# A change to a kernel

A Trainium2 kernel in Tile. Each change is traced through the code before it is run; then its result is given, and at the end why.

## The inputs

From the reference program:

~~~python
D_MODEL = 1024
BATCH = 1
SEQ = 256
DEPTH = 2
HEAD_DIM = 64
ROPE_THETA = 10000.0
A_Q_HEADS = 8
A_KV_HEADS = 2
A_WINDOW = 128
A_BLOCK = 128
B_Q_HEADS = 8
B_Q_RANK = 256
B_IDX_HEADS = 8
B_IDX_DIM = HEAD_DIM
B_TOPK_MAX = 256
B_QBLOCK = 128
C_HEADS = 16
C_BLOCK = 256
C_TOPK = 3
C_QCHUNK = 16
D_FF = 4 * D_MODEL
N_EVEN = (DEPTH + 1) // 2
N_ODD = DEPTH // 2
DN_ALPHA = (2 * DEPTH) ** 0.25
DN_BETA = (8 * DEPTH) ** -0.25
LN_EPS = 1e-5
RMS_EPS = 1e-6
AB_WIDTHS = (A_Q_HEADS * HEAD_DIM, A_KV_HEADS * HEAD_DIM, A_KV_HEADS * HEAD_DIM,
             B_Q_RANK, HEAD_DIM, HEAD_DIM, B_IDX_DIM, B_IDX_HEADS)
AB_IN_WIDTH = sum(AB_WIDTHS)
AB_MIX_WIDTH = (A_Q_HEADS + B_Q_HEADS) * HEAD_DIM
C_WIDTH = C_HEADS * HEAD_DIM
kernel_name = "hybrid_swa_dsa_moba_deepnorm_adaln"
_drawn_inputs = setup_inputs
def setup_inputs(seed: int = 0) -> dict:
    key = jax.random.key(seed)
    ks = jax.random.split(key, 20)
    f32 = jnp.float32
    n = lambda k, shp, s: jax.random.normal(k, shp, f32) * s
    D = D_MODEL
    return {
        "x": n(ks[0], (BATCH, SEQ, D), 1.0),
        "c": n(ks[1], (BATCH, D), 1.0),
        "positions": jnp.broadcast_to(jnp.arange(SEQ, dtype=jnp.int32)[None, :], (BATCH, SEQ)),
        "ab_w_in": n(ks[2], (N_EVEN, D, AB_IN_WIDTH), D ** -0.5),
        "ab_q_norm": 1.0 + n(ks[3], (N_EVEN, B_Q_RANK), 0.02),
        "ab_w_uq": n(ks[4], (N_EVEN, B_Q_RANK, B_Q_HEADS * HEAD_DIM), B_Q_RANK ** -0.5),
        "ab_w_uiq": n(ks[5], (N_EVEN, B_Q_RANK, B_IDX_HEADS * B_IDX_DIM), B_Q_RANK ** -0.5),
        "ab_sinks": n(ks[6], (N_EVEN, A_Q_HEADS), 1.0),
        "ab_w_out": n(ks[7], (N_EVEN, AB_MIX_WIDTH, D), AB_MIX_WIDTH ** -0.5 * DN_BETA),
        "c_w_in": n(ks[8], (N_ODD, D, 3 * C_WIDTH), D ** -0.5),
        "c_w_out": n(ks[9], (N_ODD, C_WIDTH, D), C_WIDTH ** -0.5 * DN_BETA),
        "ada_w": n(ks[10], (DEPTH, 2, D, 3 * D), 0.1 * D ** -0.5),
        "ada_b": n(ks[11], (DEPTH, 2, 3 * D), 0.02),
        "ln_g": 1.0 + n(ks[12], (DEPTH, 2, D), 0.02),
        "ln_b": n(ks[13], (DEPTH, 2, D), 0.02),
        "mlp_w1": n(ks[14], (DEPTH, D, D_FF), D ** -0.5),
        "mlp_w2": n(ks[15], (DEPTH, D_FF, D), D_FF ** -0.5 * DN_BETA),
    }
def setup_inputs(seed=0):
    import zlib
    import numpy as np
    out = dict(_drawn_inputs(seed))
    spreads = {}
    factors = {'ab_q_norm': 8.0, 'ab_sinks': 8.0}
    for name, (base, spread) in spreads.items():
        noise = np.random.default_rng([zlib.crc32(name.encode()), seed]).standard_normal(out[name].shape)
        drawn = base * np.exp(spread * noise) if base else spread * noise
        out[name] = __import__('jax').numpy.asarray(drawn.astype(out[name].dtype))
    for name, factor in factors.items():
        out[name] = (out[name] * factor).astype(out[name].dtype)
    return out
~~~

## The kernel

This version passes the check below. Parts that the changes do not touch are left out, as marked.

~~~python
import math
from contextlib import ExitStack, contextmanager
import numpy as np
import concourse.bass as bass
import concourse.mybir as mybir
import concourse.tile as tile
from concourse._compat import with_exitstack
from concourse.masks import make_identity
F32 = mybir.dt.float32
BF16 = mybir.dt.bfloat16
F32R = mybir.dt.float32r
I32 = mybir.dt.int32
AF = mybir.ActivationFunctionType
ALU = mybir.AluOpType
P = 128
D = 1024
KT = 8
NB = 2
HD = 64
ALPHA = 4 ** 0.25
LN_EPS = 1e-5
RMS_EPS = 1e-6
NEG = -1e38
SENT = -2e38
BIG = 3e38
NTOP = 64
IW_SCALE = 8 ** -0.5 * 64 ** -0.5
S_ADAB, S_LNG, S_LNB, S_QN, S_SINK, S_INV, S_C, S_END = 0, 96, 128, 160, 162, 170, 202, 210
NRAW = 4
NSPLIT = 6
SPLITS_LATER, ADA_LATER, ROWS_LATER = 200, 300, 0
LATER = {("ci", 0, 0): -1000, ("ci", 0, 1): -1000, ("w2", 0, 15, 0): -300, ("w2", 0, 15, 1): -300, ("co", 1, 1): -300, ("wo", 2, 0): 400, ("ada", 1, 6): 600, ("ada", 1, 7): 600, "cM1": 30, "cO011": -300, "cO100": 100, "wO000": 60, "wO100": 120, "wO101": 60, "wO110": -40, "wY10": -80}
BEHIND = {("w1", 0, 1, 0): "moments0", ("w1", 0, 1, 1): "norm0", ("w2", 0, 0, 0): "norm0",
          **{("ci", j, part): "norm" for j in (2, 3) for part in range(2)}}
X_STEPS = ({8: 4, 9: 4}, 13), ({i: 1 for i in range(3, 11)}, 12)
DIRECT = {("ada", 0, 8): "wh", ("ada", 0, 9): "wh", ("ada", 0, 10): "wl", ("ada", 0, 11): "wl", ("ada", 1, 0): "wh", ("ada", 1, 1): "wl"}
BESIDE = {"a0": [2, 2, 2, 2], "a1": [2, 2, 2, 2], "b0": [2, 2, 0, 0], "b1": [1, 1, 1, 1], "c10": [3, 1, 1, 1]}
def cw_parts(value, bits, count):
    parts, rest = [], value
    for _ in range(count):
        e = math.floor(math.log2(abs(rest)))
        q = 2.0 ** (e - bits + 1)
        c = math.floor(rest / q) * q
        parts.append(c)
        rest -= c
    return parts
@with_exitstack
def trunk(ctx: ExitStack, tc, c, x, pos, small, ln, ada, w_g, w_g1, w_uq, w_out, c_in, c_out, w1, w2, out):
    nc = tc.nc
    const = ctx.enter_context(tc.tile_pool(name="const", bufs=1))
    wp = ctx.enter_context(tc.tile_pool(name="wp", bufs=NRAW))
    sp = ctx.enter_context(tc.tile_pool(name="sp", bufs=NSPLIT))
    hp = ctx.enter_context(tc.tile_pool(name="hp", bufs=1))
    work = ctx.enter_context(tc.tile_pool(name="work", bufs=1))
    psum = ctx.enter_context(tc.tile_pool(name="psum", bufs=1, space=bass.MemoryType.PSUM))
    def pa(name):
        return psum.tile([P, 512], F32, name=name, tag="a", bufs=2)
    def pb(name):
        return psum.tile([P, 512], F32, name=name, tag="b", bufs=2)
    def pc(name):
        return psum.tile([P, 512], F32, name=name, tag="c", bufs=2)
    def pd(name):
        return psum.tile([P, 512], F32, name=name, tag="d", bufs=2)
    def col(shape, name, bufs=4, dtype=F32):
        return work.tile(shape, dtype, name=name, tag=name, bufs=bufs)
    def by_tensor(key):
        return key[0] == "ada" and (key[1] == 0 and key[2] >= 8 or key[1] == 1 and key[2] < 6)
    @contextmanager
    def later(n):
        if not n:
            yield
            return
        at = tc.cur_priority
        tc.cur_priority = at + n
        yield
        tc.cur_priority = at + (tc.cur_priority - at - n)
    def ada_ss(i):
        return [("ada", i, k) for k in range(8)]
    def ada_g(i):
        return [("ada", i, 8 + j) for j in range(4)]
    plan = [tuple(int(n) if n.isdigit() else n for n in key.split("_")) for key in (
        "g_0 g1_0 ada_0_2 ada_0_3 g_1 g1_1 ada_0_4 ada_0_5 g_2 g1_2 ada_0_6 ada_0_7 g_3 g1_3 "
        "uq ada_0_8 ada_0_9 ada_0_10 ada_0_11 ada_1_0 ada_1_1 wo_0 ada_1_2 wo_1 ada_1_3 ada_1_4 "
        "ada_1_5 wo_2 wo_3 ada_1_6 ada_1_7"
    ).split()]
    def mlp_plan(l, more, room):
        more, p = list(more), [("w1", l, 0)]
        for i in range(16):
            p += [("w1", l, j) for j in {13: (14, 15), 14: ()}.get(i, (i + 1,)) if j < 16] + [("w2", l, i)]
            take = room[i]
            p += more[:take]
            more = more[take:]
        assert not more
        return p
    plan += mlp_plan(0, ada_g(1) + ada_ss(2) + ada_g(2) + ada_ss(3)[:6], [0, 0] + 6 * [2] + 2 * [1] + 4 * [2] + [0, 0])
    plan += [("ci", j) for j in range(8)] + ada_ss(3)[6:7] + [("ci", 8), ("ci", 9)] + ada_ss(3)[7:] + [("ci", 10), ("ci", 11)]
    plan += [("co", j) for j in range(4)]
    plan += mlp_plan(1, ada_g(3), [0, 0] + 4 * [1] + 10 * [0])
    place = {key: i for i, key in enumerate(plan)}
    source = {"ada": lambda i, o: ada[i, o], "g": lambda k: w_g[k], "g1": lambda k: w_g1[k], "uq": lambda: w_uq,
              "wo": lambda j: w_out[j], "ci": lambda j: c_in[j], "co": lambda j: c_out[j],
              "w1": lambda l, i: w1[l, i], "w2": lambda l, i: w2[l, i]}
    firsts = []
    raw, parts, state = {}, {}, {"next": 0, "taken": 0, "half": 0, "critical": None, "rows": None, "copied": None, "columns": None}
    def direct():
        return sum(key[0] in ("g", "g1") or key in DIRECT for key in plan[state["taken"]:state["next"] + 1])
    def fill():
        while state["next"] < len(plan) and state["next"] < state["taken"] + NRAW + direct():
            key = plan[state["next"]]
            src = source[key[0]](*key[1:])
            if key[0] in ("g", "g1"):
                cuts, tag = ((0, 712, 1424), "wl") if key[0] == "g" else ((0, 1024), "wh")
                parts[key] = []
                for lo, hi in zip(cuts, cuts[1:]):
                    t = sp.tile([P, 1024], F32, name="w_" + key[0], tag=tag)[:, :hi - lo]
                    nc.sync.dma_start(t, src[:, lo:hi])
                    parts[key].append(t)
                state["next"] += 1
                if key == ("g1", 0):
                    load_early(1)
                continue
            if key in DIRECT:
                parts[key] = [sp.tile([P, 1024], F32, name="w_ada", tag=DIRECT[key]) for _ in range(2)]
                for j, t in enumerate(parts[key]):
                    nc.sync.dma_start(t, src[:, j * D:(j + 1) * D])
                state["next"] += 1
                continue
            t = wp.tile([P, 2048], F32, name="w_" + "_".join(map(str, key)), tag="w")
            if key[:2] == ("ada", 0) and key[2] < 8:
                for j in range(2):
                    nc.sync.dma_start(t[:, j * D:(j + 1) * D], src[:, j * D:(j + 1) * D])
            else:
                nc.sync.dma_start(t[:, :src.shape[1]], src)
            raw[key] = t
            state["next"] += 1
    def split(dh, dl, src, eng=nc.vector):
        state["cast"] = nc.scalar.copy(dh, src)
        return eng.tensor_sub(dl, src, dh.bitcast(F32))
    def take():
        key = plan[state["taken"]]
        w = raw.get(key)
        if key in DIRECT:
            ada_rows(key, parts[key])
        elif w is None:
            pass
        elif key[0] == "uq":
            parts[key] = [w[:, :1024], w[:, 1024:]]
        elif by_tensor(key):
            with later(ROWS_LATER):
                ada_rows(key, [w[:, :D], w[:, D:]])
        elif key[0] == "ada":
            j = state["half"]
            with later(LATER.get(key, ADA_LATER)):
                state["half"] = ada_product(key, j, w[:, j * D:(j + 1) * D])
            if state["half"]:
                return
        else:
            cuts = (0, 1024, 2048)
            parts[key] = []
            for part, (lo, hi) in enumerate(zip(cuts, cuts[1:])):
                if key in (("w1", 0, 0), ("w1", 1, 0), ("w2", 0, 15)):
                    wh, wl = (work.tile([P, 1024], F32R, name=n, tag="q4", bufs=5) for n in ("wh", "wl"))
                elif key in (("wo", 0), ("co", 0)):
                    if lo == 0:
                        wide = [t.rearrange("p k q -> p (k q)") for t in new_hT()]
                    wh, wl = wide[0][:, lo:hi], wide[1][:, lo:hi]
                elif key == ("ci", 0):
                    if lo == 0:
                        wh, wl = (work.tile([P, 1040], F32R, name=n, tag="vv", bufs=2)[:, :1024] for n in ("wh", "wl"))
                    else:
                        wh = sp.tile([P, 1024], F32R, name="wh", tag="wh")
                        wl = work.tile([P, 6, 256], F32R, name="wl", tag="keys").rearrange("p a k -> p (a k)")[:, :1024]
                else:
                    wh = sp.tile([P, 1024], F32R, name="wh", tag="wh")[:, :hi - lo]
                    wl = sp.tile([P, 1024], F32R, name="wl", tag="wl")[:, :hi - lo]
                half = (*key, part)
                with later(LATER.get(half, SPLITS_LATER)):
                    state["split"] = split(wh, wl, w[:, lo:hi], nc.gpsimd if key[0] == "wo" else nc.vector)
                    behind(BEHIND.get(half), state["split"])
                if key[0] == "wo":
                    behind("exp", state["cast"])
                if half == ("w2", 0, 15, 1):
                    state["early"] = state["cast"]
                if key in (("ci", 0), ("ci", 1)):
                    firsts.append((state["cast"], state["split"]))
                parts[key].append((wh, wl))
        state["taken"] += 1
        fill()
    def beside(count=1):
        while count > 0 and state["taken"] < len(plan):
            key = plan[state["taken"]]
            if key[0] != "ada" and key not in [("wo", j) for j in range(4)]:
                break
            count -= (key[0] == "ada") * (1 + by_tensor(key))
            take()
    def need(key):
        while place[key] >= state["taken"]:
            take()
        if by_tensor(key):
            ada_columns()
            ada_end()
        return parts.get(key)
    def ahead(count):
        while count and state["taken"] < len(plan):
            if plan[state["taken"]][0] != "ada":
                count -= 1
            take()
    def mm3(ps, a, b, start, stop):
        return [nc.tensor.matmul(ps, a[0], b[0], start=start, stop=False),
                nc.tensor.matmul(ps, a[0], b[1], start=False, stop=False),
                nc.tensor.matmul(ps, a[1], b[0], start=False, stop=stop)]
    crow = work.tile([1, 1040], F32, name="crow", tag="vv", bufs=2)[:, :D]
    nc.sync.dma_start(crow, c)
    sm = const.tile([P, S_END], F32, name="sm")
    nc.sync.dma_start(sm, small)
    posi = const.tile([P, NB], I32, name="posi")
    nc.sync.dma_start(posi, pos)
    early = {}
    def load_early(k):
        for j in range(2):
            early[k, j] = work.tile([P, D], F32, name="early", tag="q4", bufs=5)
            nc.sync.dma_start(early[k, j], ada[0, k, :, j * D:(j + 1) * D])
    xt = []
    for b in range(NB):
        t = const.tile([P, D], F32, name=f"x{b}")
# ... lines 226 to 229 left out
    ones = work.tile([1, 1040], F32, name="ones", tag="vv", bufs=2)[:, :P]
    nc.gpsimd.memset(ones, 1.0)
    cB = const.tile([P, D], F32, name="cB")
# ... lines 233 to 236 left out
    cT = const.tile([P, KT], F32, name="cT")
    nc.scalar.activation(cT, sm[:, S_C:S_C + KT], AF.Silu)
    ident = const.tile([P, P], F32, name="ident")
    make_identity(nc, ident)
    four = const.tile([P, 1], F32, name="four")
    nc.vector.tensor_reduce(out=four, in_=ident[:, ::32], op=ALU.add, axis=mybir.AxisListType.X)
    identb = const.tile([P, P], BF16, name="identb")
    nc.gpsimd.tensor_copy(identb, ident)
    mA = const.tile([P, 256], F32, name="mA")
    mC = const.tile([P, 256], F32, name="mC")
# ... lines 247 to 254 left out
    sel = const.tile([24, KT, P], BF16, name="sel")
# ... lines 256 to 259 left out
    mhalf = const.tile([P, 1], F32, name="mhalf")
    nc.gpsimd.memset(mhalf, -0.5)
    def rsqrt(dst, src):
        state["pow"] = nc.gpsimd.tensor_tensor(out=dst, in0=src, in1=mhalf, op=ALU.pow)
    nsink = const.tile([P, 8], F32, name="nsink")
    nc.gpsimd.tensor_scalar(nsink, sm[:, S_SINK:S_SINK + 8], -1.0, None, op0=ALU.mult)
    mods = [const.tile([P, 24], F32, name=f"mod{i}") for i in range(4)]
    facA = [const.tile([P, KT], F32, name=f"facA{i}") for i in range(4)]
    facB = [const.tile([P, KT], F32, name=f"facB{i}") for i in range(4)]
    def ada_bias(key, j):
        _, i, o = key
        ch = o + 8 * j if o < 8 else 2 * o + j
        return mods[i][:, ch:ch + 1], sm[:, S_ADAB + 24 * i + ch:S_ADAB + 24 * i + ch + 1]
    def ada_product(key, j, w):
        junk = work.tile([P, D], BF16, name="junk", tag="junk", bufs=1)
        m, bias = ada_bias(key, j)
        state[key, j] = nc.vector.tensor_tensor_reduce(out=junk, in0=w, in1=cB, scale=1.0, scalar=bias,
                                                       op0=ALU.mult, op1=ALU.add, accum_out=m)
        if key[0] == "ada" and key[1:] in ((1, 6), (1, 7)):
            lates.append(state[key, j])
        if j == 1:
            ada_factors(key)
        return 1 - j
    lates = []
    def behind(what, m):
        if what in state:
            tc.add_manual_dep(m.ins, state[what].ins.name, mybir.DependencyInfo(
                mybir.DependencyClass.NoSync, mybir.DependencyReason.DATA))
    def in_turn(m):
        behind("turn", m)
        state["turn"] = m
    def ada_rows(key, w):
        ada_columns()
        ps = pa("ps_ada")
        for k in range(KT):
            g = slice(32 * (k % 4), 32 * (k % 4 + 1))
            in_turn(nc.tensor.matmul(ps[g, :256], cT[:, k:k + 1].to_broadcast([P, 32]),
                                     w[k // 4][:, 256 * (k % 4):256 * (k % 4 + 1)], start=k < 4, stop=k >= 4))
        state["rows"] = key, ps
    def ada_copy():
        ada_end()
        if state["rows"] is None:
            return
        (key, ps), state["rows"] = state["rows"], None
        rows = work.tile([P, 512], F32, name="adarows", tag="r2", bufs=8)[:, :256]
        behind("exp", nc.scalar.copy(rows, ps[:, :256]))
        state["copied"] = key, ps, rows
    def ada_columns():
        ada_end()
        ada_copy()
        if state["copied"] is None:
            return
        (key, ps, rows), state["copied"] = state["copied"], None
        for j in range(2):
            in_turn(nc.tensor.matmul(ps[:, 256 + j:257 + j], rows[:, j * P:(j + 1) * P], four, start=True, stop=True))
        state["columns"] = key, ps
    def ada_end():
        if state["columns"] is None:
            return
        (key, ps), state["columns"] = state["columns"], None
        _, i, o = key
        a, z, step = (o, o + 9, 8) if o < 8 else (2 * o, 2 * o + 2, 1)
        behind("least", nc.vector.tensor_add(mods[i][:, a:z:step], ps[:, 256:258],
                                             sm[:, S_ADAB + 24 * i + a:S_ADAB + 24 * i + z:step]))
        ada_factors(key)
# ... lines 325 to 341 left out
    def row_bcast(cols, name):
# ... lines 343 to 351 left out
        rows = work.tile([24, P], BF16, name="bcrows", tag="bcrows", bufs=2)
        nc.scalar.copy(rows, ps[:24, :P])
        r = const.tile([P, D], F32, name=name, tag=name, bufs=1)
# ... lines 355 to 360 left out
    def gate_row(i):
        need(("ada", i, 11))
        gc = col([P, KT], "gcol", 2)
        nc.vector.tensor_scalar_add(gc, mods[i][:, 16:24], 1.0)
        return row_bcast(gc, "gateB")
    def ln_rows(i):
        t = [const.tile([P, D], F32, name=n, tag=n, bufs=1) for n in ("lngB", "lnbB")]
        for j in range(2):
            nc.sync.dma_start(t[j], ln[j, i:i + 1].to_broadcast([P, D]))
        return t
    def new_hT():
        return [hp.tile([P, KT, 256], F32R, name=n, tag=n) for n in ("hTh", "hTl")]
    def modulate(src, b, i, hT):
        for h in range(2):
# ... lines 375 to 378 left out
            t = work.tile([P, 4, P], F32, name="h32", tag="r2", bufs=8)
# ... lines 380 to 389 left out
    def project(ps, hT, b, pieces, n=512):
        per = KT // 4
        for k in range(KT):
            wh, wl = need(pieces[k // 4])[k // per % 2]
            s = slice((k % per) * n, (k % per + 1) * n)
            q = slice(b * P, (b + 1) * P)
            mm3(ps[:, :n], (hT[0][:, k, q], hT[1][:, k, q]), (wh[:, s], wl[:, s]), k == 0, k == KT - 1)
    def rope(src, heads, b, dsts, eng=nc.vector):
        t1 = work.tile([P, 8, HD], F32, name="rope1", tag="r2", bufs=8)[:, :heads]
        t2 = work.tile([P, 8, HD], F32, name="rope2", tag="r2", bufs=8)[:, :heads]
        cs = cosT[:, b:b + 1, :].to_broadcast([P, heads, HD])
        lo = sinT[:, b:b + 1, :32].to_broadcast([P, heads, 32])
        hi = sinT[:, b:b + 1, 32:].to_broadcast([P, heads, 32])
        eng.tensor_mul(t1, src, cs)
        eng.tensor_mul(t2[:, :, :32], src[:, :, 32:], lo)
        eng.tensor_mul(t2[:, :, 32:], src[:, :, :32], hi)
        for d, view in dsts:
            state["vector"] = eng.tensor_add(d, view(t1), view(t2))
    plain = lambda t: t
    def evac(ps, n=512):
        t = work.tile([P, 512], F32, name="evac", tag="r2", bufs=8)
        nc.scalar.copy(t[:, :n], ps[:, :n])
        return t
    def heads_of(t):
        return t.rearrange("p (h d) -> p h d", d=HD)
    def to_T(srcs, dst):
        ps = pc("ps_T")
        for j, s in enumerate(srcs):
            nc.tensor.transpose(ps[:, j * P:(j + 1) * P], s, ident)
        for d, rows in dst:
            nc.scalar.copy(d[rows], ps[rows, :len(srcs) * P].rearrange("p (n q) -> p n q", q=P))
    def attend(b, qT, kT, vv, mask, y, apart, sinks, side=""):
# ... lines 422 to 426 left out
        for p0 in (0, 2):
            pv = pd("ps_pv")
            for half in range(2):
                ada_copy()
                pipe.append(half_step(b, p0, half, qT, kT, vv, mask, y, heads, head, sinks, negm, pv))
                advance()
                count = next(room)
                beside(count) if count else ada_columns()
                yield
    pipe = []
    def advance():
        for s in pipe[::-1]:
            if next(s, pipe) is pipe:
                pipe.remove(s)
    def drain():
        while pipe:
            advance()
    def half_step(b, p0, half, qT, kT, vv, mask, y, heads, head, sinks, negm, pv):
        nk = P * (b + 1)
        ps = pb("ps_s")
        pr = work.tile([P, 2, 256], F32, name="prob", tag="prob", bufs=3)
# ... lines 448 to 463 left out
        flat = work.tile([P, 512], F32, name="probT", tag="probT", bufs=2)[:, :2 * nk]
# ... lines 465 to 486 left out
        nc.vector.tensor_mul(yv, pv[:, :, :, :64], den.to_broadcast([P, 2, 2, HD]))
    def together(*gens):
        gens = list(gens)
        while gens:
            for g in list(gens):
                if next(g, gens) is gens:
                    gens.remove(g)
    def y_half(y, yT, h):
        ps = pc("ps_yT")
        for j in range(4):
            nc.tensor.transpose(ps[:, j * P:(j + 1) * P], y[:, (4 * h + j) * P:(4 * h + j + 1) * P], ident)
        t = evac(ps)
        split(yT[0][:, 4 * h:4 * h + 4], yT[1][:, 4 * h:4 * h + 4], t.rearrange("p (n q) -> p n q", q=P))
    def new_yT(b):
        hi = work.tile([P, KT, P], F32R, name="yTh", tag="q4", bufs=5)
        if b == 0:
            return hi, work.tile([P, KT, P], F32R, name="yTl", tag="q4", bufs=5)
        lo = work.tile([P, 1040], F32R, name="yTl", tag="vv", bufs=2)[:, :D]
        return hi, lo.rearrange("p (n q) -> p n q", n=KT)
    def out_part(ps, yT, key, kq, start, stop):
        halves = need(key)
        for k in range(4):
            wh, wl = halves[k // 2]
            s = slice((k % 2) * 512, (k % 2 + 1) * 512)
            kt = 4 * kq + k
            mm3(ps, (yT[0][:, kt], yT[1][:, kt]), (wh[:, s], wl[:, s]), start and k == 0, stop and k == 3)
    def new_z():
        return work.tile([P, D], F32, name="z", tag="w4", bufs=2), col([P, 2, 6], "stats")
    def residual(b, h, ps, gB, zst):
        z, st = zst
        s = slice(h * 512, (h + 1) * 512)
        m = nc.vector.tensor_mul(z[:, s], ps, gB[:, s])
        nc.vector.scalar_tensor_tensor(z[:, s], in0=xt[b][:, s], scalar=ALPHA, in1=z[:, s], op0=ALU.mult, op1=ALU.add)
        return m, nc.vector.bn_stats(st[:, h], z[:, s])
    def moments(st):
        mv = col([P, 2], "mv")
        nc.vector.bn_aggr(mv, st.rearrange("p a s -> p (a s)"))
        rs = col([P, 1], "rs")
        state["moments"] = nc.vector.tensor_scalar_add(rs, mv[:, 1:2], LN_EPS)
        rsqrt(rs, rs)
        return mv, rs
    def norm(b, zst):
        z, st = zst
        mv, rs = moments(st)
        state["moments%d" % b] = state["moments"]
        for h in range(2):
            s = slice(h * 512, (h + 1) * 512)
            m = nc.vector.tensor_scalar(z[:, s], z[:, s], mv[:, 0:1], rs, op0=ALU.subtract, op1=ALU.mult)
            state["norm"] = state["norm%d" % b] = m
    def new_x(zs, gb):
        for b in range(NB):
            for h in range(2):
                s = slice(h * 512, (h + 1) * 512)
                behind("vector", nc.vector.tensor_mul(xt[b][:, s], zs[b][0][:, s], gb[0][:, s]))
                yield
                behind("vector", nc.vector.tensor_add(xt[b][:, s], xt[b][:, s], gb[1][:, s]))
                yield
    def renew(finish, gb, i):
        need(("ada", i, 7))
        zs = [new_z() for b in range(NB)]
        hT = new_hT()
# ... lines 548 to 561 left out
    xT = [work.tile([P, 4, 256], F32, name=f"xT{h}", tag="w4", bufs=2) for h in range(2)]
# ... lines 563 to 567 left out
    def group(ps, b, k, hk, s):
        w = need(("g", k // 2))[k % 2]
        nc.tensor.matmul(ps[b][:, :s.stop - s.start], hk[:, b * P:(b + 1) * P], w[:, s], start=k == 0, stop=k == KT - 1)
    for k in range(KT):
        if k < 2:
            for j in range(2):
                ada_product(("ada", 0, k), j, early[k, j])
        else:
            need(("ada", 0, k))
        if k == 0:
            h32 = hp.tile([P, KT, 256], F32, name="h32", tag="hTh")
# ... lines 579 to 590 left out
    posf = const.tile([P, NB], F32, name="posf")
    m = nc.vector.tensor_copy(posf, posi)
    tc.add_manual_dep(m.ins, state[("ada", 0, 1), 1].ins.name, mybir.DependencyInfo(
        mybir.DependencyClass.NoSync, mybir.DependencyReason.DATA))
    ang = const.tile([P, NB, 32], F32, name="ang")
    for b in range(NB):
        nc.vector.tensor_scalar_mul(ang[:, b], sm[:, S_INV:S_INV + 32], posf[:, b:b + 1])
    kk = const.tile([P, NB, 32], F32, name="kk")
# ... lines 599 to 605 left out
    cosT = const.tile([P, NB, HD], F32, name="cosT")
    sinT = const.tile([P, NB, HD], F32, name="sinT")
# ... lines 608 to 614 left out
    warm = const.tile([P, 1], F32, name="warm")
    nc.scalar.activation(warm, cosT[:, 0, :1], AF.Exp)
    acc, g0 = g0, work.tile([P, 1040], F32, name="g0", tag="vv", bufs=2)
# ... lines 618 to 622 left out
    pair = work.tile([P, 4, 256], F32, name="pair", tag="pair")
    mB, cqT = pair[:, :2], pair[:, 2:]
    keys = work.tile([P, 6, 256], F32, name="keys", tag="keys")
# ... lines 626 to 629 left out
    iw = work.tile([P, NB, 8], F32, name="iw")
    vB = work.tile([P, NB, 65], F32, name="vB")
    vA = work.tile([P, NB, 2, 65], F32, name="vA")
    nc.gpsimd.memset(vB[:, :, 64:], 1.0)
    nc.gpsimd.memset(vA[:, :, :, 64:], 1.0)
    for b in range(NB):
        t = g0[b]
        sq = work.tile([P, D], BF16, name="junk", tag="junk", bufs=1)
        ss = col([P, 1], "ss")
        nc.vector.tensor_tensor_reduce(out=sq[:, :256], in0=t[:, :256], in1=t[:, :256], scale=1.0, scalar=0.0,
                                       op0=ALU.mult, op1=ALU.add, accum_out=ss)
        nc.vector.tensor_scalar(ss, ss, 1.0 / 256, RMS_EPS, op0=ALU.mult, op1=ALU.add)
        rsqrt(ss, ss)
        cqn = work.tile([P, 256], F32, name="cqn", tag="prob2", bufs=2)
        nc.vector.tensor_scalar_mul(cqn, t[:, :256], ss)
        ps = pc("ps_cq")
        for j in range(2):
            nc.tensor.transpose(ps[:, j * P:(j + 1) * P], cqn[:, j * P:(j + 1) * P], ident)
        for j in range(2):
            nc.scalar.activation(cqT[:, j, b * P:(b + 1) * P], ps[:, j * P:(j + 1) * P], AF.Copy,
                                 scale=sm[:, S_QN + j:S_QN + j + 1])
    for b in range(NB):
        t = g0[b]
        q = slice(b * P, (b + 1) * P)
        kd = work.tile([P, 4, 2, HD], F32, name="kd", tag="r2", bufs=8)[:, :2]
        rope(t[:, 256:512].rearrange("p (a t d) -> p a t d", a=2, t=2)[:, :, 0, :], 2, b,
             [(kd[:, :, 0], plain), (kd[:, :, 1], plain)])
        ps = pc("ps_kd")
        for j in range(2):
            nc.tensor.transpose(ps[:, j * P:(j + 1) * P], kd[:, j].rearrange("p a d -> p (a d)"), ident)
        for half in range(2):
            rows = slice(half * HD, (half + 1) * HD)
            nc.scalar.copy(ikT[half][rows, q], ps[rows, P:2 * P])
        for half in range(2):
            rows = slice(half * HD, (half + 1) * HD)
            nc.scalar.copy(bkT[half][rows, q], ps[rows, :P])
        nc.gpsimd.tensor_copy(vB[:, b, :64], t[:, 320:384])
        nc.vector.tensor_scalar_mul(iw[:, b], t[:, 448:456], IW_SCALE)
    def q4(name):
        return work.tile([P, 4, 256], F32, name=name, tag="q4", bufs=5)
    def to_qT(qf, dst, b):
        n = P // len(dst)
        to_T([qf[:, j * P:(j + 1) * P] for j in range(4)],
             [(d[:, :, b * P:(b + 1) * P], slice(i * n, (i + 1) * n)) for i, d in enumerate(dst)])
    iqT, aqT = q4("iqT"), q4("aqT")
    bqT = work.tile([P, 1040], F32, name="bqT", tag="vv", bufs=2)[:, :1024].rearrange("p (n q) -> p n q", n=4)
    hf = lambda t: t.rearrange("p (h q) d -> p h q d", h=2)
    def b_queries(which, b):
        ps = pa("ps_uq")
        q = slice(b * P, (b + 1) * P)
        for k in range(2):
            w = need(("uq",))[k]
            nc.tensor.matmul(ps, cqT[:, k, q], w[:, which * 512:which * 512 + 512], start=k == 0, stop=k == 1)
        return ps
    def b_rope(ps, dst, b):
        qr = work.tile([P, 8, HD], F32, name="qr", tag="r2", bufs=8)
        rope(heads_of(ps), 8, b, [(qr, plain)])
        to_qT(qr.rearrange("p h d -> p (h d)"), dst, b)
    def a_rope(ps, b):
        qr = work.tile([P, 4, 2, HD], F32, name="qr", tag="r2", bufs=8)
        rope(heads_of(ps), 8, b, [(qr.rearrange("p q h d -> p h q d"), hf)])
        to_qT(qr.rearrange("p q h d -> p (q h d)"), [aqT], b)
    def a_krope(t, b):
        kr = work.tile([P, 8, HD], F32, name="kr", tag="r2", bufs=8)
        rope(heads_of(t[:, :P]), 2, b, [(kr[:, :2], plain)])
        nc.vector.tensor_copy(vA[:, b, :, :64], heads_of(t[:, P:256]))
        ps = pc("ps_T")
        nc.tensor.transpose(ps[:, :P], kr[:, :2].rearrange("p h d -> p (h d)"), ident)
        for half in range(2):
            rows = slice(half * HD, (half + 1) * HD)
            nc.scalar.copy(akT[half][rows, b * P:(b + 1) * P], ps[rows, :P])
    def index(b):
        nk = P * (b + 1)
        m = mC[:, P:] if b == 0 else mC
        sc = work.tile([P, 256], F32, name="score", tag="prob2", bufs=2)
        first = True
        for p0 in (0, 2):
            for half in range(2):
                ps = pb("ps_i")
                rl = work.tile([P, 2, 256], F32, name="rl", tag="prob", bufs=3)
                for j in range(2):
                    nc.tensor.matmul(ps[:, j * 256:j * 256 + nk], iqT[:, p0 + j, b * P:(b + 1) * P],
                                     ikT[half][:, :nk], start=True, stop=True)
                nc.scalar.activation(rl[:, :, :nk], ps.rearrange("p (j k) -> p j k", j=2)[:, :, :nk], AF.Relu)
                for j in range(2):
                    hd = 2 * (p0 + j) + half
                    nc.vector.scalar_tensor_tensor(sc[:, :nk], in0=rl[:, j, :nk], scalar=iw[:, b, hd:hd + 1],
                                                   in1=(m if first else sc[:, :nk]), op0=ALU.mult, op1=ALU.add)
                    first = False
        return sc
    def select(b, sc):
        nk = P * (b + 1)
        m = mC[:, P:] if b == 0 else mC
        for r in range(NTOP // 8):
            mx = col([P, 8], "mx")
            nc.vector.max(out=mx, in_=sc[:, :nk])
            nc.vector.match_replace(out=sc[:, :nk], in_to_replace=mx, in_values=sc[:, :nk], imm_value=SENT)
            if r % 2 and r < NTOP // 8 - 1:
                yield
        nc.vector.scalar_tensor_tensor(mB[:, b, :nk], in0=m, scalar=SENT, in1=sc[:, :nk], op0=ALU.add, op1=ALU.subtract)
    ys = [work.tile([P, D], F32, name=f"y{b}", tag="w4", bufs=2) for b in range(NB)]
    def a_prep(b):
        a_krope(ak[b], b)
        a_rope(aq[b], b)
    def a_side(b):
        yield from attend(b, aqT, lambda p, half: akT[half], lambda kb, hd: vA[:, kb, hd // 4], mA[:, P:] if b == 0 else mA,
                          ys[b][:, :512], True, True, "a%d" % b)
    def b_side(b):
        yield from attend(b, bqT, lambda p, half: bkT[half], lambda kb, hd: vB[:, kb], mB[:, b, :P * (b + 1)], ys[b][:, 512:],
                          False, False, "b%d" % b)
    scores = [None, None]
    def index_keys(b):
        scores[b] = index(b)
    def steps(*todo):
        for f, *args in todo:
            with later(LATER.get(names[f] + str(args[0]), 0)):
                f(*args)
            yield
    def iq(b):
        b_rope(b_queries(1, b), [iqT], b)
    def bq(b):
        b_rope(b_queries(0, b), [bqT], b)
    a_prep(0)
    iq(0)
    iq(1)
    with later(40):
        for b in range(NB):
            bq(b)
    picks = {}
    def pick(b):
        if b not in picks:
            picks[b] = select(b, scores[b])
        next(picks[b], None)
    todo = {"i": index_keys, "q": bq, "s": pick, "a": a_prep, "k": iq}
    names = {f: n for n, f in todo.items()}
    st = ["a0", "i0 a1 i1 s0", "a1", "s0 s0 s0 s1", "b0", "b1"]
    side = lambda n: (a_side if n[0] == "a" else b_side)(int(n[1]))
    ops = lambda t: steps(*[(todo[n[0]], int(n[1])) for n in t.split()])
    together(side(st[0]), ops(st[1]))
    together(side(st[2]), ops(st[3]))
    def mixed_out(ys, name, i, first, second, under_first, under_second, after):
        yT, accs, zs, got = [None, None], {}, {}, {}
        got["ln"] = ln_rows(i)
        def step(s):
            op, *n = s
            b = int(n[0]) if n else 0
            if op in todo:
                with later(LATER.get(s, 0)):
                    todo[op](b)
            if op == "Y":
                if n[1] == "0":
                    yT[b] = new_yT(b)
                with later(LATER.get(name[0] + s, 0)):
                    y_half(ys[b], yT[b], int(n[1]))
                if n[1] == "1":
                    zs[b] = new_z()
            elif op == "O":
                h, kq = int(n[1]), int(n[2])
                if (b, h) not in accs:
                    accs[b, h] = pa("ps_out")
                need((name, 2 * h + kq))
                with later(LATER.get(name[0] + s, 0)):
                    out_part(accs[b, h], yT[b], (name, 2 * h + kq), kq, kq == 0, kq == 1)
            elif op == "G":
                with later(LATER.get(name[0] + s, 0)):
                    got["gate"] = gate_row(i)
            elif op == "R":
                with later(LATER.get(name[0] + s, 0)):
                    residual(b, int(n[1]), accs[b, int(n[1])], got["gate"], zs[b])
            elif op == "N":
                with later(LATER.get(name[0] + s, 0)):
                    norm(b, zs[b])
            elif op == "M":
                if b == 0:
                    need(("ada", i + 1, 7))
                    got["h"] = new_hT()
                with later(LATER.get(name[0] + s, -100)):
                    modulate(zs[b][0], b, i + 1, got["h"])
        def go(todo):
            for group in todo.split("|"):
                for s in group.split():
                    step(s)
                yield
        together(first, go(under_first))
        together(second, go(under_second))
        while lates:
            behind("least", lates.pop())
        drain()
        together(go(after))
        def rest():
            step("M1")
            return new_x([zs[0], zs[1]], got["ln"])
        return got["h"], rest
    hT, rest = mixed_out(ys, "wo", 0, side(st[4]), side(st[5]),
                         "s1 Y00 | s1 | s1 O000 Y10 | O100",
                         "G | | Y01 O001 R00",
                         "O010 O011 R01 N0 Y11 | M0 O101 | O110 R10 | O111 R11 | N1")
    def mlp(l, hT, rest, rows):
        held = l == 0
        steps, at = X_STEPS[l]
        acc = [[(pd if b else pa)("ps_m2") for h in range(2)] for b in range(NB)]
        us = {}
        def first(i):
            halves = need(("w1", l, i))
            ps = pb("ps_m1")
            for f in range(2):
                for k in range(KT):
                    wh, wl = halves[k // 4]
                    s = slice((k % 4) * 256 + f * P, (k % 4) * 256 + (f + 1) * P)
                    mm3(ps[:, f * 256:(f + 1) * 256], (wh[:, s], wl[:, s]), (hT[0][:, k], hT[1][:, k]), k == 0, k == KT - 1)
            r = work.tile([P, 512], F32, name="relu", tag="r2", bufs=8)
            uh = work.tile([P, 512], F32R, name="uh", tag="r2", bufs=8)
            ul = work.tile([P, 512], F32R, name="ul", tag="r2", bufs=8)
            m = nc.scalar.activation(r, ps, AF.Relu)
            if held and i == 15:
                behind("early", m)
            nc.scalar.activation(r, r, AF.Square)
            state["vector"] = split(uh, ul, r)
            us[i] = uh, ul
        def first_tokens(i, b):
            halves = need(("w1", l, i))
            q = slice(b * P, (b + 1) * P)
            ps = pb("ps_m1")[:, :256]
            for k in range(KT):
                wh, wl = halves[k // 4]
                s = slice((k % 4) * 256, (k % 4 + 1) * 256)
                mm3(ps, (hT[0][:, k, q], hT[1][:, k, q]), (wh[:, s], wl[:, s]), k == 0, k == KT - 1)
            r = work.tile([P, 512], F32, name="relu", tag="r2", bufs=8)
            if b == 0:
                us[i] = [work.tile([P, 512], F32R, name=n, tag="r2", bufs=8) for n in ("uh", "ul")]
            nc.scalar.activation(r[:, :256], ps, AF.Relu)
            pt = pc("ps_u")
            for f in range(2):
                nc.tensor.transpose(pt[:, f * P:(f + 1) * P], r[:, f * P:(f + 1) * P], ident)
            nc.scalar.activation(r[:, 256:], pt[:, :256], AF.Square)
            split(*(u.rearrange("p (f t) -> p f t", f=2)[:, :, q] for u in us[i]),
                  r[:, 256:].rearrange("p (f t) -> p f t", f=2))
        def second(i, b, h):
            halves = need(("w2", l, i))
            for f in range(2):
                s = slice(f * 256 + b * P, f * 256 + (b + 1) * P)
                wh, wl = halves[f]
                o = slice(h * 512, (h + 1) * 512)
                for m in mm3(acc[b][h], (us[i][0][:, s], us[i][1][:, s]), (wh[:, o], wl[:, o]),
                             i == 0 and f == 0, i == 15 and f == 1):
                    if i > 13 or b and i == 13:
                        behind("last", m)
                        state["last"] = m
        need(("w1", l, 1))
        for i in range(2):
            first_tokens(i, 0)
        more = rest()
        for i in range(2):
            first_tokens(i, 1)
        for i in range(16):
            if i >= 1:
                need(("w2", l, i - 1))
            if held and i == 15:
                need(("w2", l, i))
                ahead(2)
            if i > 1:
                first(i)
            if held and i == 15:
                for cast, low in firsts:
                    behind("cast", cast)
                behind("vector", firsts[0][1])
            if i == at:
                gB, gb = rows()
            for _ in range(steps.get(i, 0)):
                next(more)
            if i < 15:
                need(("w1", l, i + 1))
            if 1 <= i < 15:
                for b in range(NB):
                    for h in range(2):
                        if not (b and i == 14):
                            second(i - 1, b, h)
        need(("w2", l, 15))
        def finish(b, zst):
            for i in range(14 - b, 15) if held or not b else ():
                for h in range(2):
                    second(i, b, h)
            for h in range(2):
                for i in range(13, 16) if b and not held else (15,):
                    second(i, b, h)
                m, done = residual(b, h, acc[b][h], gB, zst)
                behind("firsts" if held and b else None if held else "done", m)
                state["done"] = done
        return finish, gb
    finish, gb = mlp(0, hT, rest, lambda: (gate_row(1), ln_rows(1)))
    hT, more = renew(finish, gb, 2)
    ys = [work.tile([P, D], F32, name=f"y{b}", tag="w4", bufs=2) for b in range(NB)]
    def c_project(g, got):
        qT = q4("cqT_")
        kT = [q4("ckT_"), work.tile([P, 4 + 2 * g, 256], F32, name="ckT_", tag=("pair", "keys")[g])[:, :4]]
        for half in range(2):
            nc.gpsimd.memset(kT[half][(1 - half) * HD:(2 - half) * HD], 0.0)
        vv = work.tile([P, 1040], F32, name="vv", tag="vv", bufs=2)
        vv = vv.rearrange("p (b h e) -> p b h e", b=NB, h=8)
        got += [qT, kT, vv]
        nc.gpsimd.memset(vv[:, :, :, 64:], 1.0)
        def products(part, b):
            ps = (pd if g == 0 and b else pa)("ps_c")
            project(ps, hT, b, [("ci", 6 * g + 2 * part), ("ci", 6 * g + 2 * part + 1)])
            if part == 2:
                nc.scalar.copy(vv[:, b, :, :64], heads_of(ps))
            else:
                b_rope(ps, ([qT], kT)[part], b)
        for part, b in ([(0, 0), (1, 0), (0, 1), (1, 1)] if g == 0 else [(0, 0), (0, 1), (1, 0), (1, 1)]) + [(2, 0), (2, 1)]:
            products(part, b)
            if b == 1:
                ahead(1)
            if g == 0 and (part, b) != (0, 0):
                for _ in range(2):
                    next(more, None)
            yield
    def c_attend(g, got, blocks=range(NB)):
        qT, kT, vv = got
        for b in blocks:
            yield from attend(b, qT, lambda p, half: kT[half][:, p], lambda kb, hd: vv[:, kb, hd], mC[:, P:] if b == 0 else mC,
                              ys[b][:, g * 512:(g + 1) * 512], False, False, "c%d%d" % (g, b))
    got = [[], []]
    together(c_project(0, got[0]))
    together(c_attend(0, got[0]), c_project(1, got[1]))
    hT, rest = mixed_out(ys, "co", 2, c_attend(1, got[1], [0]), c_attend(1, got[1], [1]),
                         "| | Y00 | | O000 | | Y10",
                         "G | O100 | Y01 O001 R00 | O010 | O011 R01 | N0",
                         "Y11 O101 O110 R10 O111 R11 N1 M0")
    finish, gb = mlp(1, hT, rest, lambda: (gate_row(3), ln_rows(3)))
    zs = [new_z() for b in range(NB)]
    for b in range(NB):
        finish(b, zs[b])
        z = zs[b][0]
        mv, rs = moments(zs[b][1])
        for s in (slice(0, 512), slice(512, D)):
            nc.vector.scalar_tensor_tensor(z[:, s], in0=z[:, s], scalar=mv[:, 0:1], in1=gb[0][:, s],
                                           op0=ALU.subtract, op1=ALU.mult)
        cuts = (0, 512, 768, D) if b else (0, 512, D)
        for q, lo, hi in zip((nc.sync, nc.scalar, nc.sync), cuts, cuts[1:]):
            nc.vector.scalar_tensor_tensor(xt[b][:, lo:hi], in0=z[:, lo:hi], scalar=rs, in1=gb[1][:, lo:hi],
                                           op0=ALU.mult, op1=ALU.add)
            q.dma_start(out[b * P:(b + 1) * P, lo:hi], xt[b][:, lo:hi])
def _ktiles(w, cols):
    k = w.shape[0] // P
    return w[:, cols].reshape(k, P, -1).transpose(1, 0, 2).reshape(P, -1)
def _layout(a):
    arrs = {}
    arrs["c"] = a["c"]
    arrs["x"] = a["x"][0]
    arrs["pos"] = a["positions"][0].reshape(NB, P).T
    lane = lambda v: v.reshape(-1, P).T
    small = [lane(a["ada_b"].reshape(-1)), lane(a["ln_g"].reshape(-1)), lane(a["ln_b"].reshape(-1)),
             lane(a["ab_q_norm"][0]), np.broadcast_to(a["ab_sinks"], (P, 8)),
             np.broadcast_to((10000.0 ** (-np.arange(0, HD, 2, dtype=np.float32) / np.float32(HD))).astype(np.float32)[None], (P, 32)),
             lane(a["c"].reshape(-1))]
    arrs["ln"] = np.stack([a["ln_g"].reshape(4, D), a["ln_b"].reshape(4, D)])
    arrs["small"] = np.concatenate(small, axis=1)
    aw = a["ada_w"].reshape(4, D, 3 * D).transpose(0, 2, 1)
    pairs = [c for k in range(8) for c in (k, 8 + k)] + list(range(16, 24))
    arrs["ada"] = aw.reshape(4, 24, P, D)[:, pairs].reshape(4, 12, 2, P, D).transpose(0, 1, 3, 2, 4).reshape(4, 12, P, 2 * D)
    for i, o in [(0, o) for o in range(8, 12)] + [(1, o) for o in range(6)]:
        m = a["ada_w"].reshape(4, D, 24, P)[i][:, pairs[2 * o:2 * o + 2]].reshape(D, 2 * P)
        arrs["ada"][i, o] = _ktiles(m, slice(None))
    w = a["ab_w_in"][0]
    halves = lambda m: np.stack([m[:, :m.shape[1] // 2], m[:, m.shape[1] // 2:]])
    arrs["w_g"] = np.concatenate([w[:, 768:], w[:, 512:768]], axis=1).reshape(4, 2, P, 712).transpose(0, 2, 1, 3).reshape(4, P, -1)
    arrs["w_g1"] = _ktiles(w, slice(0, 512)).reshape(P, 4, 1024).transpose(1, 0, 2)
    arrs["w_uq"] = _ktiles(np.concatenate([a["ab_w_uq"][0], a["ab_w_uiq"][0]], axis=1), slice(None))
    proj = lambda m, n: np.concatenate([halves(_ktiles(m, slice(s, s + 512))) for s in n])
    arrs["w_out"] = proj(a["ab_w_out"][0], (0, 512))
    arrs["c_in"] = proj(a["c_w_in"][0], (0, 1024, 2048, 512, 1536, 2560))
    arrs["c_out"] = proj(a["c_w_out"][0], (0, 512))
    arrs["w1"] = np.stack([np.stack([_ktiles(m, slice(256 * i, 256 * i + 256)) for i in range(16)]) for m in a["mlp_w1"]])
    arrs["w2"] = a["mlp_w2"].reshape(2, 16, 2, P, D).transpose(0, 1, 3, 2, 4).reshape(2, 16, P, 2 * D)
    return {k: np.ascontiguousarray(v) for k, v in arrs.items()}
def kernel(**inputs):
    import concourse.bacc as bacc
    from concourse.bass_utils import run_bass_kernel_spmd as run
    arrs = _layout({k: np.asarray(v) for k, v in inputs.items()})
    nc = bacc.Bacc("TRN2", target_bir_lowering=False, num_devices=1)
    args = {k: nc.dram_tensor(f"in_{k}_dram", v.shape, mybir.dt.from_np(v.dtype), kind="ExternalInput").ap()
            for k, v in arrs.items()}
    o = nc.dram_tensor("out_0_dram", (NB * P, D), F32, kind="ExternalOutput").ap()
    with tile.TileContext(nc) as tc:
        trunk(tc, out=o, **args)
    r = run(nc, [{f"in_{k}_dram": v for k, v in arrs.items()}], core_ids=[0])
    return r.results[0]["out_0_dram"].reshape(1, NB * P, D)
~~~

## The check

Each version is built for the chip and then run in the instruction-level simulator with its race detector on. The run must end, and the outputs must be finite and agree with the reference within bounds. A version can fail by a data race, a semaphore race, a deadlock, NaN or inf, wrong values, a read of memory that it has not written, or a refusal by the build. The simulator fills memory that was never written with NaN and refuses most reads of bytes that still belong to an earlier tile. Tile gives a tile its slot at its first write; tiles of one tag take their slots in the order in which the code first writes them, while other ready work may be reordered; a deadlock over slots is found when the kernel is built.

## Change 1, to the kernel above

~~~diff
--- before.py
+++ after.py
@@ -1,5 +1,6 @@
 import math
 from contextlib import ExitStack, contextmanager
+from itertools import islice
 import numpy as np
 import concourse.bass as bass
 import concourse.mybir as mybir
@@ -29,7 +30,7 @@
 NRAW = 4
 NSPLIT = 6
 SPLITS_LATER, ADA_LATER, ROWS_LATER = 200, 300, 0
-LATER = {("ci", 0, 0): -1000, ("ci", 0, 1): -1000, ("w2", 0, 15, 0): -300, ("w2", 0, 15, 1): -300, ("co", 1, 1): -300, ("wo", 2, 0): 400, ("ada", 1, 6): 600, ("ada", 1, 7): 600, "cM1": 30, "cO011": -300, "cO100": 100, "wO000": 60, "wO100": 120, "wO101": 60, "wO110": -40, "wY10": -80}
+LATER = {("ci", 0, 0): -1000, ("ci", 0, 1): -1000, ("w2", 0, 15, 0): -300, ("w2", 0, 15, 1): -300, ("co", 1, 1): -300, ("wo", 2, 0): 400, ("ada", 1, 6): 600, ("ada", 1, 7): 600, "cM1": 30, "cV": 40, "cO011": -300, "cO100": 100, "wO000": 60, "wO100": 120, "wO101": 60, "wO110": -40, "wY10": -80}
 BEHIND = {("w1", 0, 1, 0): "moments0", ("w1", 0, 1, 1): "norm0", ("w2", 0, 0, 0): "norm0",
           **{("ci", j, part): "norm" for j in (2, 3) for part in range(2)}}
 X_STEPS = ({8: 4, 9: 4}, 13), ({i: 1 for i in range(3, 11)}, 12)
@@ -790,6 +791,9 @@
                 need((name, 2 * h + kq))
                 with later(LATER.get(name[0] + s, 0)):
                     out_part(accs[b, h], yT[b], (name, 2 * h + kq), kq, kq == 0, kq == 1)
+            elif op == "V":
+                with later(LATER[name[0] + s]):
+                    next(second)
             elif op == "G":
                 with later(LATER.get(name[0] + s, 0)):
                     got["gate"] = gate_row(i)
@@ -950,9 +954,10 @@
                               ys[b][:, g * 512:(g + 1) * 512], False, False, "c%d%d" % (g, b))
     got = [[], []]
     together(c_project(0, got[0]))
-    together(c_attend(0, got[0]), c_project(1, got[1]))
+    second = c_project(1, got[1])
+    together(c_attend(0, got[0]), islice(second, 5))
     hT, rest = mixed_out(ys, "co", 2, c_attend(1, got[1], [0]), c_attend(1, got[1], [1]),
-                         "| | Y00 | | O000 | | Y10",
+                         "V | | Y00 | | O000 | | Y10",
                          "G | O100 | Y01 O001 R00 | O010 | O011 R01 | N0",
                          "Y11 O101 O110 R10 O111 R11 N1 M0")
     finish, gb = mlp(1, hT, rest, lambda: (gate_row(3), ln_rows(3)))
~~~

### Trace

1. The diff, hunk by hunk.
 - Import: `islice` becomes available.
 - `LATER`: gains `"cV": 40`, a priority shift.
 - `step` in `mixed_out`: a new op `"V"` runs `next(second)` under `later(40)`.
 - Call site: `second = c_project(1, got[1])`; `together` gets `islice(second, 5)` instead of the whole generator. It touches tags "q4", "keys", "vv", "a" and the weights `("ci", 6..11)`.
 - `under_first` string of "co": `"V | | Y00 ..."` replaces `"| | Y00 ..."`, so the former empty first group now holds V.

2. Trips of `c_project(1, got[1])`. With g = 1 the list is (0,0), (0,1), (1,0), (1,1), (2,0), (2,1): six trips, each ending in `yield`. The setup (`qT`, `kT`, the two memsets, `vv`, `got += [qT, kT, vv]`, the memset of `vv[:, :, :, 64:]`) runs on the first `next`. `islice(second, 5)` therefore delivers trips (0,0) through (2,0). Does its sixth `next` pull another item from the generator? A Python islice with stop 5 ends without drawing a sixth, so the generator stays suspended after (2,0), and `together` removes the islice object.

3. What is still owed: `products(2, 1)`. It projects with `("ci", 10)` and `("ci", 11)` and then runs `nc.scalar.copy(vv[:, b, :, :64], heads_of(ps))` with b = 1, followed by `ahead(1)`. That copy is the only printed writer of `vv[:, 1, :, :64]` for group 1; the memset covers index 64 only. `got[1]` already holds three entries, so the unpacking `qT, kT, vv = got` works.

4. Key handling for V. The group string gives s = "V", hence op = "V", n = [], b = 0. `LATER[name[0] + s]` is `LATER["cV"]` = 40, present. "V" is not in `todo` (keys i, q, s, a, k). The "wo" call has no V in its strings, so it is untouched.

5. Which object does `next(second)` advance? `step` is nested in `def mixed_out(ys, name, i, first, second, under_first, under_second, after)`. Name lookup from `step` reaches the enclosing `mixed_out` first, and there `second` is a parameter. In the "co" call that argument is `c_attend(1, got[1], [1])`. The trunk-level `second`, the `c_project` generator, is hidden by the parameter. No NameError arises, and a valid generator advances.

6. Following the consequence. `together(first, go(under_first))` runs the first step of attention for block 0, then V. V enters `attend` for b = 1 and appends its first half step to `pipe`. Later `together(second, go(under_second))` resumes the same generator for its remaining steps. No other line names the projection generator, so `products(2, 1)` is never traced.

7. Could the early attention step itself deadlock over tag "d" (`bufs=2`)? The order of `pd("ps_pv")` is block 0 p0=0, block 1 p0=0, block 0 p0=2, block 1 p0=2. The third needs the first slot, whose users finish with block 0's second half step. The fourth comes after block 0 is complete and needs an earlier slot again. No cycle shows. Parts of `attend` and `half_step` are left out, but this finding does not depend on them.

8. Do the weights get stuck? `products(2, 0)` already takes both ci 10 and ci 11 and reads their splits, so those slots are released by their readers. The missing `ahead(1)` only delays takes, which `need(("co", 0))` performs later in the plan's order.

9. Who reads the missing bytes? For b = 1, `nk = P * (b + 1)` = 256, two key blocks, and the values come through `lambda kb, hd: vv[:, kb, hd]`. Block kb = 1 covers floats 520 to 1039 of each partition. The lines in `half_step` issuing the product are left out, but the accessor and 256 keys call for kb = 1. Heads 0 to 7 at columns 0 to 63 there have no write in this tile.

10. What lies there? Tag "vv" has 2 buffers, and this slot earlier served other tiles, such as g0, bqT or the split of ci 0. The bytes are thus an earlier tile's, which the simulator refuses; anything never written would be NaN. Either way the unwritten read comes before any comparison of outputs.

11. Weighing. The new LATER key, islice count and slots of tag "d" hold. The shadowed `second` is certain on every schedule: V's half is never computed, and block 1's value product reads an unwritten half of `vv`. NaN or wrong values would only follow from that read. The forecast is a failure by a read of another tile's or unwritten bytes.

Verdict before the run: it reads memory that it has not written, or goes out of bounds (chance of passing: 3 in 100).

### Result

The version read memory that it had not written, or went out of bounds.

~~~text
RuntimeError: Attempt to read data for sbuf tensor vv_3656 (id: 644) accessed memory that's potentially conflicting with
  - wh_3152 (line 170, id: 569)
~~~

## Trying a fix

Step 5 found it: the parameter `second` hides the projection generator. The message's `vv_3656` (id 644) is group 1's `vv`, whose block 1 values stay unwritten. `wh_3152` (id 569, line 170) is the earlier tile in that slot, likely the `("ci", 0)` split of tag "vv".

~~~diff
--- before.py
+++ after.py
@@ -794,5 +794,5 @@
             elif op == "V":
                 with later(LATER[name[0] + s]):
-                    next(second)
+                    next(c_last)
             elif op == "G":
                 with later(LATER.get(name[0] + s, 0)):
@@ -955,6 +955,6 @@
     got = [[], []]
     together(c_project(0, got[0]))
-    second = c_project(1, got[1])
-    together(c_attend(0, got[0]), islice(second, 5))
+    c_last = c_project(1, got[1])
+    together(c_attend(0, got[0]), islice(c_last, 5))
     hT, rest = mixed_out(ys, "co", 2, c_attend(1, got[1], [0]), c_attend(1, got[1], [1]),
                          "V | | Y00 | | O000 | | Y10",
~~~

`c_last` is hidden by no parameter, so V runs `products(2, 1)` and its copy before block 1's attention is traced. `ahead(1)` then takes `("co", 0)` after the last projection has read `hT`, so the reused "hTh" and "hTl" slots free in order. `ps_c` precedes `ps_out` in tag "a", and "vv" gains no tile. The remaining risk is a slot cycle from the later projection or the shift of 40 through left-out lines; none shows, so a pass is likely. Chance of passing: 91 in 100.

The patched version passed the check.

The run confirms that the renamed generator reaches V and that no read is refused; the patched version was not run on a chip. The patch cures the fault and keeps all of the change, with the last projection still held back and the shift of 40 in place. It adds no order and gives up nothing. The remaining risk named in the forecast, a slot cycle, did not appear. No other printed place has the slip.

## Why change 1 failed

Python resolves a free name to the nearest enclosing function that binds it, and a parameter binds it; this is the language's rule, seen in the code. Before the change `together` held the projection generator itself and ran it to its end, so no lookup by name was needed.

A chip would be harmed too (not run): attention would take leftover bytes as values, since the projection is missing from the program.

The trace in hindsight. The forecast was right. Step 5 decided it; steps 3 and 9 turned the finding into the missing write and the read of kb = 1. The counts hold on recounting: six trips, five drawn, seven groups in the "co" string before and after, and floats 520 to 1039 for the second half.

Step 10 left the former tenant open among g0, bqT and the split of ci 0; the message points to the last. Steps 7 and 9 leaned on `attend` and `half_step`, which are partly left out. The refusal bears out the read of step 9. Step 7 is borne out too: a deadlock over slots is found when the kernel is built, and this version got past the build to a refused read in the simulator. The pass of the patched version does not test step 7, since there V advances the projection and block 1's attention takes no early step.

To carry over. When a change makes a nested function use a variable defined at the outer level, check whether any function between that use and the outer definition binds the same name, as a parameter or by an assignment, then check that a generator cut short by `islice` still reaches its last write.
